# A change to a kernel

A Trainium2 kernel in raw Bass. Each change is traced through the code before it is run; then its result is given, and at the end why.

## The inputs

From the reference program:

~~~python
D_MODEL = 1024
BATCH = 1
SEQ = 512
DEPTH = 1
D_MIX = D_MODEL
A_HEADS = 8
A_HEAD_DIM = 64
A_WIDTH = A_HEADS * A_HEAD_DIM
IDX_HEADS = 8
IDX_DIM = 32
TOPK_MAX = 256
B_HEADS = 8
B_NOPE_DIM = 64
B_ROPE_DIM = 32
B_V_DIM = 64
B_WIDTH = B_HEADS * B_V_DIM
Q_LORA = 256
KV_LORA = 128
ROPE_THETA = 10000.0
Q_BLOCK = 128
DEEPNORM_ALPHA = (2 * DEPTH) ** 0.25
DEEPNORM_BETA = (8 * DEPTH) ** -0.25
LN_EPS = 1e-5
RMS_EPS = 1e-6
IN_SPLITS = (A_WIDTH, A_WIDTH, A_WIDTH, A_WIDTH, IDX_HEADS * IDX_DIM, IDX_DIM, IDX_HEADS,
             Q_LORA, KV_LORA, B_ROPE_DIM, B_WIDTH)
D_IN = sum(IN_SPLITS)
kernel_name = "hymba_dsa_mla_deepnorm_layer"
_drawn_inputs = setup_inputs
def setup_inputs(seed: int = 0) -> dict:
    key = jax.random.key(seed)
    ks = jax.random.split(key, 10)
    x = jax.random.normal(ks[0], (BATCH, SEQ, D_MODEL), jnp.float32)
    positions = jnp.broadcast_to(jnp.arange(SEQ, dtype=jnp.int32), (BATCH, SEQ))
    col_scale = jnp.concatenate([
        jnp.ones((2 * A_WIDTH,), jnp.float32),
        jnp.full((A_WIDTH,), DEEPNORM_BETA, jnp.float32),
        jnp.ones((D_IN - 3 * A_WIDTH,), jnp.float32)])
    w_in = jax.random.normal(ks[1], (DEPTH, D_MODEL, D_IN), jnp.float32) * (D_MODEL ** -0.5) * col_scale
    q_norm_g = 1.0 + 0.01 * jax.random.normal(ks[2], (DEPTH, Q_LORA), jnp.float32)
    w_uq = jax.random.normal(ks[3], (DEPTH, Q_LORA, B_HEADS * (B_NOPE_DIM + B_ROPE_DIM)), jnp.float32) * (Q_LORA ** -0.5)
    kv_norm_g = 1.0 + 0.01 * jax.random.normal(ks[4], (DEPTH, KV_LORA), jnp.float32)
    ukv_scale = jnp.concatenate([jnp.ones((B_NOPE_DIM,), jnp.float32),
                                 jnp.full((B_V_DIM,), DEEPNORM_BETA, jnp.float32)])
    w_ukv = (jax.random.normal(ks[5], (DEPTH, KV_LORA, B_HEADS, B_NOPE_DIM + B_V_DIM), jnp.float32)
             * (KV_LORA ** -0.5) * ukv_scale).reshape(DEPTH, KV_LORA, B_HEADS * (B_NOPE_DIM + B_V_DIM))
    w_out = jax.random.normal(ks[6], (DEPTH, D_MIX, D_MODEL), jnp.float32) * (D_MIX ** -0.5) * DEEPNORM_BETA
    ln_g = 1.0 + 0.01 * jax.random.normal(ks[7], (DEPTH, D_MODEL), jnp.float32)
    ln_b = 0.01 * jax.random.normal(ks[8], (DEPTH, D_MODEL), jnp.float32)
    return {"x": x, "positions": positions, "w_in": w_in, "q_norm_g": q_norm_g,
            "w_uq": w_uq, "kv_norm_g": kv_norm_g, "w_ukv": w_ukv, "w_out": w_out,
            "ln_g": ln_g, "ln_b": ln_b}
def setup_inputs(seed=0):
    import zlib
    import numpy as np
    out = dict(_drawn_inputs(seed))
    spreads = {}
    factors = {'q_norm_g': 8.0, 'w_uq': 3.33, 'kv_norm_g': 8.0, 'ln_g': 5.73, 'ln_b': 5.982}
    for name, (base, spread) in spreads.items():
        noise = np.random.default_rng([zlib.crc32(name.encode()), seed]).standard_normal(out[name].shape)
        drawn = base * np.exp(spread * noise) if base else spread * noise
        out[name] = __import__('jax').numpy.asarray(drawn.astype(out[name].dtype))
    for name, factor in factors.items():
        out[name] = (out[name] * factor).astype(out[name].dtype)
    return out
~~~

## The kernel

This version passes the check below. Parts that the changes do not touch are left out, as marked.

~~~python
import numpy as np
import concourse.bass as bass
from concourse import mybir
from contextlib import ExitStack
P = 128
SEQ, D_MODEL = 512, 1024
TT = SEQ // P
KT = D_MODEL // P
A_HEADS, A_DIM = 8, 64
A_WIDTH = A_HEADS * A_DIM
IDX_HEADS, IDX_DIM = 8, 32
TOP_K = min(256, SEQ // 4)
B_HEADS, NOPE, ROPE_D, V_DIM = 8, 64, 32, 64
# ... lines 14 to 18 left out
BANK = 512
FREQ_A, FREQ_B = A_DIM // 2, ROPE_D // 2
# ... lines 21 to 23 left out
def build(nc, x, xT, positions, freqs, w_in, q_norm_g, w_uq, kv_norm_g, w_ukv, w_out, ln_g, ln_b, out):
    f32, f32r, i32 = mybir.dt.float32, mybir.dt.float32r, mybir.dt.int32
    ACT, ALU = mybir.ActivationFunctionType, mybir.AluOpType
    c0 = 4 * A_WIDTH
    N_IDX = IDX_HEADS * IDX_DIM + IDX_DIM + IDX_HEADS
    N_LAT = Q_LORA + KV_LORA + ROPE_D
    GROUPS = [(c0, N_IDX), (c0 + N_IDX, N_LAT), (0, BANK), (A_WIDTH, BANK), (2 * A_WIDTH, BANK),
              (3 * A_WIDTH, BANK), (c0 + N_IDX + N_LAT, BANK)]
    G_IDX, G_LAT, G_Q, G_K, G_V, G_GA, G_GB = range(7)
# ... lines 33 to 37 left out
    LOADS = [(w_in_v[:, 2 * q:2 * q + 2, c:c + n], n) for c, n in GROUPS for q in range(KT // 2)]
    C_UQN = 2 * len(LOADS)
    LOADS.append((w_uq_v[:, :, 0:B_HEADS * NOPE], B_HEADS * NOPE))
    C_UQP = 2 * len(LOADS)
    LOADS.append((w_uq_v[:, :, B_HEADS * NOPE:B_HEADS * B_QK], B_HEADS * ROPE_D))
    C_UKN = 2 * len(LOADS)
    C_UKV = C_UKN + 1
    LOADS.append((w_ukv_v, BANK))
    C_OUT = 2 * len(LOADS)
    LOADS += [(w_out_v[:, k], BANK) for k in range(KT)]
# ... lines 48 to 50 left out
    def width(c):
        return LOADS[c // 2][1]
    ORDER = [3, 2, 1, 0]
    HEADS = A_HEADS
# ... lines 55 to 60 stand in the diff
        return v, m, h, (m + 1) * P
    O_AFTER = [NU_A + HEADS * (i + 1) + OT_AT - T_LAG for i in range(TT - 1)] + [NU]
    slots = []
    for u in range(NU + 1):
        if u < NU:
            slots.append(u)
        for i in range(TT):
            for b in range(2):
                if u == O_AFTER[i] + b * (i < TT - 1):
                    slots.append((i, b))
    OUT_AT = [NU_A + HEADS * (i + 1) + OT_AT + 2 for i in range(TT)]
# ... lines 72 to 77 stand in the diff
    x_hi = sb("x_hi", 0, [P, KT, SEQ], f32r)
    x_lo = sb("x_lo", 16, [P, KT, SEQ], f32r)
    qbT = sb("qbT", 0, [B_QK, B_HEADS, SEQ])
    kaT_swap = sb("kaT_swap", 178, [P, A_HEADS, SEQ], f32r)
    wo_lo_a = sb("wo_lo_a", 178, [P, KT // 2, 2, BANK], f32r)
    w_hi = sb("w_hi", 32, [P, RING, BANK], f32r)
    w_lo = sb("w_lo", 48, [P, RING, BANK], f32r)
    wo_hi = sb("wo_hi", 32, [P, KT, 2, BANK], f32r)
    w_raw = sb("w_raw", 64, [P, RING, BANK])
    qpe_tok = sb("qpe_tok", 76, [P, TT, B_HEADS * ROPE_D])
    x_res = sb("x_res", 64, [P, 2, D_MODEL])
    lng = sb("lng", 72, [P, D_MODEL])
    lnb = sb("lnb", 76, [P, D_MODEL])
    iqT = sb("iqT", 80, [P, IDX_HEADS, SEQ - P], f32r)
    ikT = sb("ikT", 92, [P, SEQ], f32r)
    latT_hi = sb("latT_hi", 80, [P, QL_T + 1, SEQ], f32r)
# ... lines 94 to 99 stand in the diff
    x_raw = sb("x_raw", 98, [P, KT, SEQ])
    iq_st = sb("iq_st", 98, [P, TT - 1, IDX_HEADS, 4, IDX_DIM])
    ik_st = sb("ik_st", 110, [P, TT, 4, IDX_DIM])
    kaT = sb("kaT", 98, [P, A_HEADS, SEQ], f32r)
    wo_lo_b = sb("wo_lo_b", 98, [P, KT // 2, 2, BANK], f32r)
    q_tok = sb("q_tok", 114, [P, TT, A_WIDTH])
    k_tok = sb("k_tok", 122, [P, TT, A_WIDTH])
    kbT = sb("kbT", 114, [B_QK, B_HEADS, SEQ])
    relu = sb("relu", 130, [P, 4, BANK])
    q_tmp = sb("q_tmp", 130, [P, 2, BANK])
    vb = sb("vb", 130, [P, TT, B_HEADS * V_DIM])
    idx_tok = sb("idx_tok", 138, [P, TT, N_IDX])
    lat_tok = sb("lat_tok", 143, [P, TT, N_LAT])
    gate = sb("gate", 138, [P, TT, D_MODEL])
# ... lines 114 to 131 stand in the diff
        return y_last if i == TT - 1 else y
    SCORE_AT = {1: 0, 2: 2 * P, 3: 5 * P}
    at = 0
    def col(n):
# ... lines 136 to 142 left out
    neg_max, row_sum, rinv = col(8), col(NU), col(HEADS)
    stats, aggr, rstd = col(24), col(3), col(1)
    minus_half, unused = col(2 * TT), col(1)
    with ExitStack() as ctx:
        ps = ctx.enter_context(nc.psum_tensor("ps", [P, 8, BANK], f32))
        acc, side = ps[:, 0:4], ps[:, 4:8]
        ps_o, ps_y, ps_s, ps_pT = ps[:, 0:2], ps[:, 2:4], ps[:, 4:6], ps[:, 6:8]
        def sem(name):
            return ctx.enter_context(nc.semaphore(name))
        x_loaded = [sem(f"x_loaded{i}") for i in range(5)]
        w_loaded = [sem(f"w_loaded{i}") for i in range(RPAIR)]
        pos_loaded, norm_g_loaded, ln_loaded = sem("pos_loaded"), sem("norm_g_loaded"), sem("ln_loaded")
        xres_loaded = [sem(f"xres_loaded{i}") for i in range(2)]
        kaT_swapped, kpe_copied, stored = sem("kaT_swapped"), sem("kpe_copied"), sem("stored")
        const_ready = sem("const_ready")
        x_hi_ready, x_lo_ready = sem("x_hi_ready"), sem("x_lo_ready")
        w_hi_ready, w_lo_ready = sem("w_hi_ready"), sem("w_lo_ready")
        warm_ready = sem("warm_ready")
        wo_hi_ready = sem("wo_hi_ready")
        wo_lo_ready = sem("wo_lo_ready")
        chunk_used = sem("chunk_used")
        acc_ready = sem("acc_ready")
        side_ready = sem("side_ready")
        acc_read = [sem(f"acc_read{i}") for i in range(4)]
        side_read = [sem(f"side_read{i}") for i in range(4)]
        trig_arg_ready, trig_ready = sem("trig_arg_ready"), sem("trig_ready")
        idx_split = sem("idx_split")
        relu_used = sem("relu_used")
        lat_ms_ready, lat_rs_ready = sem("lat_ms_ready"), sem("lat_rs_ready")
        lat_normed, lat_hi_ready = sem("lat_normed"), sem("lat_hi_ready")
        kpe_rotated, qpe_rotated = sem("kpe_rotated"), sem("qpe_rotated")
        q_step, q_rotated = sem("q_step"), sem("q_rotated")
        k_rotated = sem("k_rotated")
        a_hi_ready = sem("a_hi_ready")
        bias_ready = sem("bias_ready")
# ... lines 178 to 183 stand in the diff
        var_ready, rstd_ready = sem("var_ready"), sem("rstd_ready")
        dve_step = sem("dve_step")
        block = ctx.enter_context(nc.Block())
        F_IQ, F_IK = 0, 2 * (TT - 1)
        F_LOGIT = F_IK + 1
        F_LAT = F_LOGIT + (TT - 1) * IDX_HEADS
        F_QT = F_LAT + QL_T + 1
# ... lines 191 to 196 left out
        A_END = A_VB + TT
        A_QPET, A_KPET = A_END + 2, A_END + 6
        def seen(n):
            return 2 * (n // 4)
        def last_seen(fills, bank):
            return seen([n for n in fills if n % 4 == bank][-1]) + 2
        ACC_LAST = [last_seen([*range(A_END), A_QPET, A_QPET + 1, A_KPET], b) for b in range(4)]
        SIDE_LAST = [last_seen(range(F_END), b) for b in range(4)]
        def wait_chunk_used(eng, c):
            g, k = divmod(c, KT)
            if k < KT - 1:
                eng.wait_ge(chunk_used, (KT - 1) * g + k + 1)
            else:
                eng.wait_ge(acc_ready, TT * (g + 1))
        def wait_tok(eng, g, m):
            eng.wait_ge(acc_read[m], 2 * (g + 1))
# ... lines 213 to 218 stand in the diff
            else:
                eng.wait_ge(w_hi_ready, C_OUT + j - RING + 1)
        @block.sync
        def _(sp):
            def load(q):
                if q >= RPAIR and 2 * q < C_OUT + RING:
                    sp.wait_ge(w_lo_ready, 2 * (q - RPAIR) + 2)
                elif q >= RPAIR:
                    sp.wait_ge(w_lo_ready, C_OUT + q - RPAIR - C_OUT // 2 + 1)
                    sp.wait_ge(wo_lo_ready, q - RPAIR - C_OUT // 2 + 1)
                src, n = LOADS[q]
                s = 2 * (q % RPAIR)
                sp.dma_start(w_raw[:, s:s + 2, 0:n], src).then_inc(w_loaded[q % RPAIR], 16)
            xT_v = xT.rearrange("(k p) t -> p k t", p=P)
            for q, (a, b) in enumerate(((0, 1), (1, 2), (2, 4), (4, 6), (6, 8))):
# ... lines 234 to 243 left out
            for n in range(F_KT, F_END):
                sp.wait_ge(side_read[n % 4], seen(n) + 2)
                h = 2 * (n - F_KT)
                for a in range(2):
                    sp.dma_start(kaT_swap[A_DIM * a:A_DIM * (a + 1), h:h + 2, :].bitcast(f32),
                                 kaT[A_DIM * (1 - a):A_DIM * (2 - a), h:h + 2, :].bitcast(f32)).then_inc(kaT_swapped, 16)
# ... lines 250 to 252 left out
            sp.wait_ge(acc_read[2], ACC_LAST[2])
            sp.dma_start(kbT[NOPE:B_QK, 1:B_HEADS, :],
                         kbT[NOPE:B_QK, 0:1, :].broadcast_to([ROPE_D, B_HEADS - 1, SEQ])).then_inc(kpe_copied, 16)
# ... lines 256 to 259 left out
            sp.dma_start(lng[:, :], ln_g.broadcast_to([P, D_MODEL])).then_inc(ln_loaded, 16)
            sp.dma_start(lnb[:, :], ln_b.broadcast_to([P, D_MODEL])).then_inc(ln_loaded, 16)
# ... lines 262 to 273 left out
        def _(pool):
# ... lines 275 to 283 left out
            def rotate_queries(m):
# ... lines 285 to 288 left out
                src, t1, t2 = (v.rearrange("p (h a f) -> p h a f", a=2, f=FREQ_A)
# ... lines 290 to 293 left out
                for a in range(2):
                    pool.tensor_tensor(t1[:, :, a], src[:, :, a], cos, ALU.mult).then_inc(q_step, 1)
                    pool.tensor_tensor(t2[:, :, a], src[:, :, 1 - a], sin, ALU.mult).then_inc(q_step, 1)
                pool.wait_ge(q_step, 4 * (m + 1))
                pool.tensor_tensor(src[:, :, 0], t1[:, :, 0], t2[:, :, 0], ALU.subtract).then_inc(q_rotated, 1)
                pool.tensor_tensor(src[:, :, 1], t1[:, :, 1], t2[:, :, 1], ALU.add).then_inc(q_rotated, 1)
            for c in range(C_OUT):
# ... lines 301 to 303 left out
                pool.tensor_tensor(w_lo[:, s, 0:n], w_raw[:, s, 0:n], w_hi[:, s, 0:n], ALU.subtract).then_inc(w_lo_ready, 1)
# ... lines 305 to 308 left out
                if c in Q_ROTATE_AT:
                    rotate_queries(Q_ROTATE_AT.index(c))
            for m in range(TT):
# ... lines 312 to 316 left out
                n = B_HEADS * ROPE_D
                src, t1, t2 = (v.rearrange("p (h a f) -> p h a f", a=2, f=FREQ_B)
                               for v in (qpe_tok[:, m, :], tmp[:, 0, 0:n], tmp[:, 1, 0:n]))
                cos, sin = (trig[:, j, m, FREQ_A:NFREQ].unsqueeze(1).broadcast_to([P, B_HEADS, FREQ_B]) for j in (1, 0))
                for a in range(2):
                    pool.tensor_tensor(t1[:, :, a], src[:, :, a], cos, ALU.mult).then_inc(q_step, 1)
                    pool.tensor_tensor(t2[:, :, a], src[:, :, 1 - a], sin, ALU.mult).then_inc(q_step, 1)
# ... lines 324 to 329 stand in the diff
                wait_wo_hi(pool, c - C_OUT)
                if k == 0:
                    pool.wait_ge(scores_ready, NU_A)
                pool.tensor_tensor(wo_lo(k, 0), w_raw[:, c % RING, :], wo_hi[:, k, 0], ALU.subtract).then_inc(w_lo_ready, 1)
# ... lines 334 to 337 left out
        def _(act):
            act.dma_start(w_raw[:, 0:2, 0:N_IDX], LOADS[0][0]).then_inc(w_loaded[0], 16)
            def split_hi(c):
                n, s = width(c), c % RING
                act.wait_ge(w_loaded[(c // 2) % RPAIR], 16 * (c // 2 // RPAIR + 1))
                if c >= C_OUT:
                    k, half = divmod(c - C_OUT, 2)
                    dst = wo_hi[:, k, half]
                else:
                    dst = w_hi[:, s, 0:n]
                    if c >= RING:
                        wait_chunk_used(act, c - RING)
                act.activation(dst, w_raw[:, s, 0:n], ACT.Copy).then_inc(w_hi_ready, 1)
            def evac_group(g):
                dst = {G_IDX: idx_tok, G_LAT: lat_tok, G_Q: q_tok, G_K: k_tok, G_V: va}.get(g, gate)
                off = A_WIDTH if g == G_GB else 0
                n = GROUPS[g][1]
                if g == G_GA:
# ... lines 356 to 358 left out
                for m in range(TT):
                    act.wait_ge(acc_ready, TT * g + m + 1)
                    act.activation(dst[:, m, off:off + n], acc[:, m, 0:n],
                                   ACT.Silu if g in (G_GA, G_GB) else ACT.Copy).then_inc(acc_read[m], 2)
            for k in range(KT):
                act.wait_ge(x_loaded[k if k < 2 else 1 + k // 2], 16)
                act.activation(x_hi[:, k, :], x_raw[:, k, :], ACT.Copy).then_inc(x_hi_ready, 1)
                split_hi(k)
            def evac_idxT(n):
                act.wait_ge(side_ready, n + 1)
                if n < F_IK:
                    m, quad = divmod(n, 2)
                    dst = iqT[:, 4 * quad:4 * quad + 4, m * P:(m + 1) * P]
                else:
                    dst = ikT[:, :].rearrange("p (a b) -> p a b", a=4)
                act.activation(dst, side[:, n % 4].rearrange("p (a b) -> p a b", a=4), ACT.Copy).then_inc(side_read[n % 4], 2)
            def relu_unit(i):
                n, N = F_LOGIT + i, (2 + i // IDX_HEADS) * P
# ... lines 377 to 379 left out
                act.activation(relu[:, i % 4, 0:N], side[:, n % 4, 0:N], ACT.Relu, scale=IDX_DIM ** -0.5).then_inc(side_read[n % 4], 2)
# ... lines 381 to 387 left out
            def high_parts(first, i):
                dst, n = (qaT if first == F_QT else kaT), first + i
                act.wait_ge(side_ready, n + 1)
                for a in range(2):
                    rows = slice(A_DIM * a, A_DIM * (a + 1))
                    act.activation(dst[rows, 2 * i + a, :], side[rows, n % 4], ACT.Copy).then_inc(a_hi_ready, 1)
# ... lines 394 to 430 left out
            for m in range(TT):
                act.wait_ge(acc_ready, A_QPE + m + 1)
                act.activation(qpe_tok[:, m, :], acc[:, m, 0:B_HEADS * ROPE_D], ACT.Copy).then_inc(acc_read[m], 2)
            act.wait_ge(const_ready, 5)
            act.activation(unused, minus_half[:, 0:1], ACT.Exp)
            def evac_qpeT(j):
                quad, r = divmod(j, 2)
                act.wait_ge(acc_ready, A_END + quad + 1)
                ins = act.activation(qbT[NOPE:B_QK, 4 * quad + r, :], ps_y[32 * r:32 * r + 32, quad], ACT.Copy)
                if r == 1:
                    ins.then_inc(acc_read[2 + quad], 1)
            def exp_unit(u):
                N = unit(u)[3]
                act.wait_ge(masked_ready, u + 1)
                act.activation(probs[:, u % NPROBS, 0:N], probs[:, u % NPROBS, 0:N], ACT.Exp, bias=neg_max[:, u % 8:u % 8 + 1],
                               scale=-1.0, accum_out=row_sum[:, u:u + 1]).then_inc(probs_ready, 1)
            for first, dst in ((A_QN, qbT), (A_KN, kbT)):
                for p in range(4):
                    act.wait_ge(acc_ready, first + p + 1)
                    act.activation(dst[0:NOPE, 2 * p, :], acc[0:NOPE, p], ACT.Copy).then_inc(acc_read[p], 1)
# ... lines 451 to 453 left out
            for m in range(TT):
                act.wait_ge(acc_ready, A_VB + m + 1)
                act.activation(vb[:, m, :], acc[:, m], ACT.Copy).then_inc(acc_read[m], 2)
            def copy_probsT(u):
                N = unit(u)[3]
# ... lines 459 to 478 stand in the diff
                    evac_qpeT(u - PET_AT - 1)
                if u == PET_AT + 7:
                    act.wait_ge(acc_ready, A_END + 3)
# ... lines 482 to 489 stand in the diff
            def step(ins):
                ins.then_inc(dve_step, 1)
                count[0] += 1
                return count[0]
            def after(ins):
                dve.wait_ge(dve_step, step(ins))
            V = nc.vector
            def x_low(k):
                dve.wait_ge(x_loaded[k if k < 2 else 1 + k // 2], 16)
                dve.wait_ge(x_hi_ready, k + 1)
                V.tensor_tensor(x_lo[:, k, :], x_raw[:, k, :], x_hi[:, k, :], ALU.subtract).then_inc(x_lo_ready, 1)
# ... lines 501 to 510 left out
            after(V.tensor_copy(pos_f, pos_i[:, :]))
            for half in range(2):
                dst = ang[:, half * nt:(half + 1) * nt].rearrange("p (t f) -> p t f", t=TT)
                last = step(V.tensor_tensor(dst, pos_f.unsqueeze(2).broadcast_to([P, TT, NFREQ]),
                                            freq_sb[:, :].unsqueeze(1).broadcast_to([P, TT, NFREQ]), ALU.mult))
            dve.wait_ge(dve_step, last)
            for half in range(2):
                s = slice(half * nt, (half + 1) * nt)
                last = step(V.tensor_scalar(turns[:, s], ang[:, s], float(1 / two_pi), 0.25 * half, ALU.mult, ALU.add))
# ... lines 520 to 529 left out
            def rope(dst, src, m, heads, half, f0, wait=None):
# ... lines 531 to 551 left out
            for m in range(TT):
# ... lines 553 to 566 left out
                V.tensor_tensor(kst[:, 2:4].bitcast(f32r), k3, kst[:, 0:2], ALU.subtract).then_inc(idx_split, 1)
            dve.wait_ge(idx_split, TT)
            for m in range(TT):
                wait_tok(dve, G_LAT, m)
                for j, (a, b) in enumerate(((0, Q_LORA), (Q_LORA, Q_LORA + KV_LORA))):
                    src = lat_tok[:, m, a:b]
# ... lines 573 to 581 left out
            for m in range(TT):
                for j, (a, b) in enumerate(((0, Q_LORA), (Q_LORA, Q_LORA + KV_LORA))):
                    last = V.tensor_scalar(lat_tok[:, m, a:b], lat_tok[:, m, a:b], lat_r[:, 2 * m + j:2 * m + j + 1],
                                           None, ALU.mult).then_inc(lat_normed, 1)
# ... lines 586 to 589 left out
            for i in range((TT - 1) * IDX_HEADS):
                m, h = 1 + i // IDX_HEADS, i % IDX_HEADS
                N = (m + 1) * P
# ... lines 593 to 597 left out
                V.scalar_tensor_tensor(out=sc, in0=relu[:, i % 4, 0:N], scalar=iw[:, m * IDX_HEADS + h:m * IDX_HEADS + h + 1],
                                       in1=causal[:, SEQ - N:SEQ] if h == 0 else sc, op0=ALU.mult,
                                       op1=ALU.add).then_inc(relu_used, 1)
# ... lines 601 to 611 left out
            V.tensor_scalar(score[:, :], score[:, :], TAKEN, NEG, ALU.not_equal, ALU.mult).then_inc(bias_ready, 1)
            for t in range(QL_T + 1):
                n = F_LAT + t
                dve.wait_ge(lat_hi_ready, t + 1)
                V.scalar_tensor_tensor(out=latT_lo[:, t, :], in0=side[:, n % 4], scalar=gq[:, t:t + 1] if t < QL_T else gkv,
                                       in1=latT_hi[:, t, :], op0=ALU.mult, op1=ALU.subtract).then_inc(side_read[n % 4], 2)
# ... lines 618 to 621 left out
            for first, dst in ((F_QT, qaT), (F_KT, kaT)):
                for h in range(A_HEADS):
                    n, a = first + h // 2, h % 2
                    rows, low = slice(A_DIM * a, A_DIM * (a + 1)), slice(A_DIM * (1 - a), A_DIM * (2 - a))
                    dve.wait_ge(a_hi_ready, 2 * (n - F_QT) + a + 1)
                    ins = V.tensor_tensor(dst[low, h, :], side[rows, n % 4], dst[rows, h, :], ALU.subtract)
                    if a == 1:
                        ins.then_inc(side_read[n % 4], 2)
            def evac_qpeT(j):
# ... lines 631 to 633 left out
                if r == 1:
                    ins.then_inc(acc_read[2 + quad], 1)
            def mask_unit(u):
                v, m, h, N = unit(u)
                a = v < TT
                bias = spans[m - 1] if a and m > 0 else causal[:, SEQ - N:SEQ]
                scale = (A_DIM if a else B_QK) ** -0.5
                dve.wait_ge(scores_ready, u + 1)
                if u == 0:
                    dve.wait_ge(bias_ready, 1)
                if u >= NPROBS:
                    dve.wait_ge(transposed, slot_of[u - NPROBS] + 1)
                V.tensor_tensor_reduce(out=probs[:, u % NPROBS, 0:N], in0=ps_s[:, u % 2, 0:N], in1=bias, scale=-scale,
                                       scalar=3.0e38, op0=ALU.add, op1=ALU.min,
                                       accum_out=neg_max[:, u % 8:u % 8 + 1]).then_inc(masked_ready, 1)
            for first, dst in ((A_QN, qbT), (A_KN, kbT)):
                for p in range(4):
                    dve.wait_ge(acc_ready, first + p + 1)
                    V.tensor_copy(dst[0:NOPE, 2 * p + 1, :], acc[NOPE:P, p]).then_inc(acc_read[p], 1)
# ... lines 653 to 655 left out
            def normalise(v):
                dve.wait_ge(pv_done, HEADS * (v + 1))
                after(V.reciprocal(rinv, row_sum[:, HEADS * v:HEADS * (v + 1)]))
                V.tensor_tensor(o_norm[:, :].rearrange("p (h d) -> p h d", h=HEADS),
                                ps_o[:, v % 2].rearrange("p (h d) -> p h d", h=HEADS),
                                rinv.unsqueeze(2).broadcast_to([P, HEADS, A_DIM]), ALU.mult).then_inc(o_ps_read, 1)
            def apply_gate(v):
# ... lines 663 to 675 stand in the diff
                if j == 0:
                    dve.wait_ge(acc_ready, A_END)
                V.tensor_copy(wo_hi[:, j // 2, j % 2], w_raw[:, c % RING, :]).then_inc(wo_hi_ready, 1)
            def wo_low(k):
# ... lines 680 to 682 left out
                if k == 0:
                    dve.wait_ge(scores_ready, NU_A)
                V.tensor_tensor(wo_lo(k, 1), w_raw[:, c % RING, :], wo_hi[:, k, 1], ALU.subtract).then_inc(wo_lo_ready, 1)
            def ln_residual(i, b):
                cols, v = PIECES[i][b], y_of(i)
                src = out_ps(i, b)
# ... lines 689 to 693 left out
                V.scalar_tensor_tensor(out=v[:, cols], in0=x_res[:, i % 2, cols], scalar=ALPHA, in1=src,
                                       op0=ALU.mult, op1=ALU.add).then_inc(out_ps_read, 1)
                dve.wait_ge(out_ps_read, 2 * i + b + 1)
                n = BANK if i < TT - 1 else BANK // 2
                for a in range(cols.start // n, cols.stop // n):
                    step(V.bn_stats(stats[:, 6 * a:6 * a + 6], v[:, a * n:(a + 1) * n]))
            def ln_stats(i):
                dve.wait_ge(dve_step, count[0])
                after(V.bn_aggr(aggr[:, 0:2], stats[:, 0:12 if i < TT - 1 else 24]))
                V.tensor_scalar(aggr[:, 2:3], aggr[:, 1:2], LN_EPS, None, ALU.add).then_inc(var_ready, 1)
            def ln_centre(i, b):
# ... lines 705 to 707 left out
                step(V.scalar_tensor_tensor(out=v[:, cols], in0=v[:, cols], scalar=aggr[:, 0:1], in1=lng[:, cols],
                                            op0=ALU.subtract, op1=ALU.mult))
            def ln_scale(i, b):
# ... lines 711 to 713 left out
                V.scalar_tensor_tensor(out=v[:, cols], in0=v[:, cols], scalar=rstd, in1=lnb[:, cols],
                                       op0=ALU.mult, op1=ALU.add).then_inc(y_ready, 1)
# ... lines 716 to 718 left out
                        (u + 9, lambda: ln_centre(t, 0)), (u + 10, lambda: ln_centre(t, 1)),
                        (u + 10, lambda: ln_scale(t, 0)), (u + 11, lambda: ln_scale(t, 1))]
            for u in range(NU):
                if u >= 2:
# ... lines 723 to 732 stand in the diff
                    wo_high(u - WO_EARLY)
                if 0 <= u - NU_A < 4:
# ... lines 735 to 742 stand in the diff
                            take()
# ... lines 744 to 753 stand in the diff
                    ln_residual(t, b)
                ln_stats(t)
                for b in pieces:
                    ln_centre(t, b)
# ... lines 758 to 760 left out
        def _(pe):
            mm = nc.tensor.matmul
            def products(dst, pairs, start, stop):
                for j, (a, b) in enumerate(pairs):
                    ins = mm(dst, a, b, start=start and j == 0, stop=stop and j == len(pairs) - 1)
                return ins
            def group(g, beside=None):
                n = GROUPS[g][1]
                for k in range(KT):
                    c = KT * g + k
                    s = c % RING
                    if c == 0:
                        pe.wait_ge(x_hi_ready, 1)
                        pe.wait_ge(w_hi_ready, 1)
                        for j, (xp, wp) in enumerate(((x_hi, w_hi), (x_lo, w_hi), (x_hi, w_lo))):
                            if j > 0:
                                pe.wait_ge((x_lo_ready, w_lo_ready)[j - 1], 1)
                            for m in range(TT):
                                ins = mm(acc[:, m, 0:n], xp[:, 0, m * P:(m + 1) * P], wp[:, 0, 0:n], start=j == 0, stop=False)
# ... lines 780 to 786 left out
                    for m in range(TT):
                        if k == 0 and g > 0:
                            pe.wait_ge(acc_read[m], 2 * g)
# ... lines 790 to 803 left out
            def idx_transposes(n):
# ... lines 805 to 807 left out
                bank = fill(n)
                for j in range(4):
                    if n < F_IK:
                        m, quad = divmod(n, 2)
                        src = iq_st[:, m, 4 * quad + j].rearrange("p a d -> p (a d)")
                    else:
                        src = ik_st[:, j].rearrange("p a d -> p (a d)")
                    ins = nc.tensor.transpose(bank[:, j * P:(j + 1) * P], src, ident[:, :])
                ins.then_inc(side_ready, 1)
            def idx_logits(i):
                m, h = 1 + i // IDX_HEADS, i % IDX_HEADS
                N = (m + 1) * P
                bank = fill(F_LOGIT + i)
# ... lines 821 to 823 left out
                mm(bank[:, 0:N], iqT[:, h, (m - 1) * P:m * P], ikT[:, 0:N], start=True, stop=True).then_inc(side_ready, 1)
            def lat_transposes():
                pe.wait_ge(lat_normed, 2 * TT)
                for t in range(QL_T + 1):
                    bank = fill(F_LAT + t)
# ... lines 829 to 831 left out
            def a_transposes(first, i):
                src, bank = (q_tok if first == F_QT else k_tok), fill(first + i)
# ... lines 834 to 867 left out
            for m in range(TT):
                pe.wait_ge(acc_read[m], seen(A_QPE + m))
# ... lines 870 to 875 left out
            for p in range(4):
                pe.wait_ge(acc_read[p], seen(A_QN + p))
# ... lines 878 to 882 left out
            def scores(u):
                v, m, h, N = unit(u)
# ... lines 885 to 887 left out
                else:
                    pe.wait_ge(masked_ready, u - 1)
# ... lines 890 to 898 left out
                else:
                    if u == NU_A:
                        for p in range(4):
                            pe.wait_ge(acc_read[p], ACC_LAST[p])
                        pe.wait_ge(kpe_copied, 16)
                    ins = mm(ps_s[:, b, 0:N], qbT[:, h, t], kbT[:, h, 0:N], start=True, stop=True)
                ins.then_inc(scores_ready, 1)
# ... lines 906 to 908 left out
            for p in range(4):
                pe.wait_ge(acc_read[p], seen(A_KN + p))
                s, cols = C_UKN % RING, slice(p * P, (p + 1) * P)
                products(acc[:, p], ((w_hi[:, s, cols], latT_hi[:, QL_T, :]), (w_hi[:, s, cols], latT_lo[:, QL_T, :]),
                                     (w_lo[:, s, cols], latT_hi[:, QL_T, :])), True, True).then_inc(acc_ready, 1)
            def qpe_transposes():
                pe.wait_ge(qpe_rotated, 2 * TT)
                for quad in range(2):
                    pe.wait_ge(acc_read[2 + quad], seen(A_QPET + quad))
# ... lines 918 to 920 left out
            def kpe_transposes():
                pe.wait_ge(kpe_rotated, TT)
                pe.wait_ge(acc_read[2], seen(A_KPET))
# ... lines 924 to 926 left out
            for m in range(TT):
                pe.wait_ge(acc_read[m], seen(A_VB + m))
                s, t0 = C_UKV % RING, slice(m * P, (m + 1) * P)
                products(acc[:, m], ((latT_hi[:, QL_T, t0], w_hi[:, s, :]), (latT_hi[:, QL_T, t0], w_lo[:, s, :]),
                                     (latT_lo[:, QL_T, t0], w_hi[:, s, :])), True, True).then_inc(acc_ready, 1)
# ... lines 932 to 942 stand in the diff
                bank = slot(slot_of[u])
                pe.wait_ge(probs_ready, u + 1)
                for j in range(m + 1):
                    ins = nc.tensor.transpose(bank[:, j * P:(j + 1) * P], probs[:, u % NPROBS, j * P:(j + 1) * P], ident[:, :])
# ... lines 947 to 970 stand in the diff
            def out_products(i, a, z):
                last = i == TT - 1
                for n in range(a, z):
                    b, r = divmod(n, 3 * KT)
                    k, j = divmod(r, 3)
                    cols = PIECES[i][b]
                    half, wcols = cols.start // BANK, slice(cols.start % BANK, cols.start % BANK + cols.stop - cols.start)
                    if b == 0 and j == 0 and k in (0, KT // 2):
                        pe.wait_ge(oT_hi_ready, 2 * i + 1 + (k > 0))
                        pe.wait_ge(oT_lo_ready, 2 * i + 1 + (k > 0))
# ... lines 981 to 983 left out
                            pe.wait_ge(wo_lo_ready, KT)
                    if r == 0:
                        if last:
# ... lines 987 to 993 stand in the diff
                            pe.wait_ge(out_ps_read, 2 * i - 1 + b)
                    o, w = ((0, wo_hi[:, k, half]), (0, wo_lo(k, half)), (1, wo_hi[:, k, half]))[j]
                    ins = mm(out_ps(i, b), oT[i % 2][:, o, k, :], w[:, wcols], start=(r == 0), stop=(r == 3 * KT - 1))
                    if r == 3 * KT - 1:
                        ins.then_inc(out_ps_ready, 1)
            oT = (oT0, oT1)
            NSTEP = 6 * KT
            per = NSTEP // HEADS
            for u in range(NU + PV_LAG):
                if 2 <= u < NU:
                    scores(u)
                if 0 <= u - T_LAG < NU:
                    transposes(u - T_LAG)
                if u - PV_LAG >= 0:
                    outputs(u - PV_LAG)
# ... lines 1009 to 1012 left out
                i, j = divmod(u - NU_A, HEADS)
                if 0 < i < TT and OT_AT <= j < OT_AT + 2:
                    o_transposes(i - 1, j - OT_AT)
                for t in range(TT - 1):
                    if 0 <= u - OUT_AT[t] < HEADS:
                        out_products(t, per * (u - OUT_AT[t]), per * (u - OUT_AT[t] + 1))
            done = per * (NU + PV_LAG - OUT_AT[TT - 2])
            out_products(TT - 2, done, NSTEP - LAST_STEPS)
            for b in range(2):
                o_transposes(TT - 1, b)
            out_products(TT - 2, NSTEP - LAST_STEPS, NSTEP)
            out_products(TT - 1, 0, 3 * KT * len(PIECES[TT - 1]))
# ... lines 1025 to 1031 stand in the diff
WO_EARLY, WO_LATE = 12, 36
Q_ROTATE_AT = [28, 33, 38, 43]
def kernel(**inputs):
    import concourse.bacc as bacc
# ... lines 1036 to 1038 left out
    uq = a["w_uq"][0].reshape(Q_LORA, B_HEADS, B_QK)
    ukv = a["w_ukv"][0].reshape(KV_LORA, B_HEADS, NOPE + V_DIM)
    def parts(w, n):
        return np.concatenate([w[:, :, :n].reshape(w.shape[0], -1), w[:, :, n:].reshape(w.shape[0], -1)], axis=1)
    freqs = np.concatenate([np.float32(10000.0) ** (-np.arange(0, d, 2, dtype=np.float32) / np.float32(d))
                            for d in (A_DIM, ROPE_D)]).astype(np.float32)
# ... lines 1045 to 1065 left out
~~~

## The check

Each version is built for the chip and then run in the instruction-level simulator with its race detector on. The run must end, and the outputs must be finite and agree with the reference within bounds. A version can fail by a data race, a semaphore race, a deadlock, NaN or inf, wrong values, a read of memory that it has not written, or a refusal by the build. The simulator fills memory that was never written with NaN and refuses most reads of bytes that still belong to an earlier tile.

## Change 1, to the kernel above

~~~diff
--- before.py
+++ after.py
@@ -55,6 +55,7 @@
     NU_A = TT * HEADS
     NU = 2 * NU_A
     NPASS = 2 * TT
+    NPAIR = TT * B_HEADS // 2
     def unit(u):
         v, h = divmod(u, HEADS)
         m = ORDER[v % TT]
@@ -72,6 +73,9 @@
     PIECES = [[slice(0, BANK), slice(BANK, D_MODEL)]] * (TT - 1) + [[slice(0, BANK), slice(BANK, BANK + BANK // 2),
                                                                     slice(BANK + BANK // 2, D_MODEL)]]
     slot_of = {x: n for n, x in enumerate(slots)}
+    VB_ORDER = [0, 1, 3, 2]
+    PAIR_AT = {NU_A + 2 * g + 2 + PV_LAG: g for g in range(NPAIR) if NU_A + 2 * g + 2 + PV_LAG < NU}
+    PAIRS_LATE = NPAIR - len(PAIR_AT)
     base = -(-nc.sbuf_base // 64) * 64
     def sb(name, kib, shape, dt=f32):
         return nc.alloc_sbuf_tensor_at(name, shape, dt, offset=base + int(kib * 1024))
@@ -94,6 +98,7 @@
     latT_lo = sb("latT_lo", 86, [P, QL_T + 1, SEQ], f32r)
     oT0 = sb("oT0", 80, [P, 2, KT, P], f32r)
     o_norm = sb("o_norm", 92, [P, A_WIDTH])
+    obT = sb("obT", 92, [P, B_HEADS // 2, P])
     tmp = sb("tmp", 94, [P, 2, BANK])
     y = sb("y", 94, [P, D_MODEL])
     y_last = sb("y_last", 0, [P, D_MODEL])
@@ -114,18 +119,22 @@
     warm = sb("warm", 154, [P, P])
     va = sb("va", 154, [P, TT, A_WIDTH])
     qaT = sb("qaT", 162, [P, A_HEADS, SEQ], f32r)
-    oT1 = sb("oT1", 162, [P, 2, KT, P], f32r)
+    oT1 = sb("oT1", 24, [P, 2, KT, P], f32r)
+    probsT_b = sb("probsT_b", 162, [P, 3, 2, BANK], f32r)
+    vb_parts = [sb(f"vb_parts{j}", kib, [P, B_HEADS // 2, 4, V_DIM], f32r) for j, kib in enumerate((174, 196, 130, 88))]
     probs = sb("probs", 16, [P, NPROBS, BANK])
     trig_tmp = sb("trig_tmp", 178, [P, 2, 2 * TT * NFREQ])
     probsT = sb("probsT", 26, [P, 3, BANK])
     causal = sb("causal", 194, [P, SEQ])
     score = sb("score", 196, [P, (2 + 3 + 4) * P])
+    half_sum = sb("half_sum", 200, [P, 2, 2, P])
     trig = sb("trig", 200.5, [P, 2, TT, NFREQ])
     ident = sb("ident", 202, [P, P])
     kpe_tok = sb("kpe_tok", 202.5, [P, TT, ROPE_D])
     small = sb("small", 203, [P, 256])
     pos_i = sb("pos_i", 204, [P, TT], i32)
     freq_sb = sb("freq_sb", 204.25, [P, NFREQ])
+    crossed = sb("crossed", 204.5, [P, 2, P])
     def wo_lo(k, half):
         return (wo_lo_a if k < KT // 2 else wo_lo_b)[:, k % (KT // 2), half]
     def y_of(i):
@@ -178,6 +187,10 @@
         scores_ready, masked_ready, probs_ready = sem("scores_ready"), sem("masked_ready"), sem("probs_ready")
         transposed, probsT_copied = sem("transposed"), sem("probsT_copied")
         pv_done = sem("pv_done")
+        probsT_lo_ready = sem("probsT_lo_ready")
+        vb_hi_ready, vb_lo_dve, vb_lo_pool = sem("vb_hi_ready"), sem("vb_lo_dve"), sem("vb_lo_pool")
+        pair_read, pair_crossed, pair_merged = sem("pair_read"), sem("pair_crossed"), sem("pair_merged")
+        gate_scaled, obT_ready = sem("gate_scaled"), sem("obT_ready")
         o_ps_read, o_ready = sem("o_ps_read"), sem("o_ready")
         oT_hi_ready, oT_lo_ready = sem("oT_hi_ready"), sem("oT_lo_ready")
         out_ps_ready, out_ps_read, y_ready = sem("out_ps_ready"), sem("out_ps_read"), sem("y_ready")
@@ -213,6 +226,8 @@
         def out_ps(i, b):
             bank = (ps_s[:, 0], ps_s[:, 1], ps_o[:, 0])[b] if i == TT - 1 else ps_y[:, b]
             return bank[:, 0:PIECES[i][b].stop - PIECES[i][b].start]
+        def pair_done(g):
+            return NU_A + 2 * (g + 1)
         def wait_wo_hi(eng, j):
             if j < RING:
                 eng.wait_ge(wo_hi_ready, j + 1)
@@ -324,6 +339,10 @@
                 pool.wait_ge(q_step, 4 * (TT + m + 1))
                 pool.tensor_tensor(src[:, :, 0], t1[:, :, 0], t2[:, :, 0], ALU.subtract).then_inc(qpe_rotated, 1)
                 pool.tensor_tensor(src[:, :, 1], t1[:, :, 1], t2[:, :, 1], ALU.add).then_inc(qpe_rotated, 1)
+            for n, j in enumerate((3, 2)):
+                pool.wait_ge(vb_hi_ready, VB_ORDER.index(j) + 1)
+                pool.tensor_tensor(vb_parts[j][:, :, 1:3], vb[:, j, :].rearrange("p (q a d) -> p q a d", a=2, d=V_DIM),
+                                   vb_parts[j][:, :, 0:4:3], ALU.subtract).then_inc(vb_lo_pool, 1)
             for k in range(KT):
                 c = C_OUT + 2 * k
                 pool.wait_ge(w_loaded[(c // 2) % RPAIR], 16 * (c // 2 // RPAIR + 1))
@@ -459,20 +478,45 @@
                 act.wait_ge(transposed, slot_of[u] + 1)
                 if u >= 3:
                     act.wait_ge(pv_done, u - 2)
-                act.activation(probsT[:, u % 3, 0:N], ps_pT[:, slot_of[u] % 2, 0:N], ACT.Copy).then_inc(probsT_copied, 1)
+                dst = probsT[:, u % 3, 0:N] if u < NU_A else probsT_b[:, u % 3, 0, 0:N]
+                act.activation(dst, ps_pT[:, slot_of[u] % 2, 0:N], ACT.Copy).then_inc(probsT_copied, 1)
             def copy_oT_hi(i, b):
                 n = slot_of[i, b]
                 if i >= 2 and b == 0:
                     act.wait_ge(out_ps_ready, 2 * (i - 1))
-                act.wait_ge(transposed, n + 1)
-                act.activation((oT0, oT1)[i % 2][:, 0, 4 * b:4 * b + 4, :],
-                               ps_pT[:, n % 2].rearrange("p (a b) -> p a b", a=4), ACT.Copy).then_inc(oT_hi_ready, 1)
+                if b == 0:
+                    act.wait_ge(transposed, n + 1)
+                    src = ps_pT[:, n % 2].rearrange("p (a b) -> p a b", a=4)
+                else:
+                    act.wait_ge(obT_ready, i + 1)
+                    src = obT[:, :, :]
+                act.activation((oT0, oT1)[i % 2][:, 0, 4 * b:4 * b + 4, :], src, ACT.Copy).then_inc(oT_hi_ready, 1)
+            def vb_high(n):
+                j = VB_ORDER[n]
+                if n == 0:
+                    act.wait_ge(scores_ready, NU_A)
+                    act.wait_ge(masked_ready, NU_A)
+                if j == 2:
+                    act.wait_ge(vb_lo_dve, 2)
+                act.activation(vb_parts[j][:, :, 0:4:3], vb[:, j, :].rearrange("p (q a d) -> p q a d", a=2, d=V_DIM),
+                               ACT.Copy).then_inc(vb_hi_ready, 1)
+            def cross_pair(g):
+                act.wait_ge(pair_read, g + 1)
+                if g >= 2:
+                    act.wait_ge(pair_merged, 2 * (g - 1))
+                act.activation(crossed[0:V_DIM, g % 2], half_sum[V_DIM:P, g % 2, 0], ACT.Copy).then_inc(pair_crossed, 1)
+                act.activation(crossed[V_DIM:P, g % 2], half_sum[0:V_DIM, g % 2, 1], ACT.Copy).then_inc(pair_crossed, 1)
             for u in range(NU + T_LAG):
                 if u >= T_LAG:
                     copy_probsT(u - T_LAG)
                 i, j = divmod(u - NU_A, HEADS)
-                if 0 < i < TT and OT_AT <= j < OT_AT + 2:
-                    copy_oT_hi(i - 1, j - OT_AT)
+                if 0 < i < TT and j == OT_AT:
+                    copy_oT_hi(i - 1, 0)
+                if 0 < i < TT and j == OT_AT + 2:
+                    copy_oT_hi(i - 1, 1)
+                g = PAIR_AT.get(u - 1)
+                if g is not None:
+                    cross_pair(g)
                 if 2 <= u < NU:
                     exp_unit(u)
                 if 0 <= u - PET_AT - 1 < 4:
@@ -482,8 +526,15 @@
                     act.activation(kbT[NOPE:B_QK, 0, :], ps_y[0:ROPE_D, 0], ACT.Copy).then_inc(acc_read[2], 2)
                 if 0 <= u - WO_LATE < RING:
                     split_hi(C_OUT + RING + u - WO_LATE)
-            for b in range(2):
-                copy_oT_hi(TT - 1, b)
+                if u == NU_A:
+                    for n in range(TT - 1):
+                        vb_high(n)
+                if u == NU_A + 1:
+                    vb_high(TT - 1)
+            copy_oT_hi(TT - 1, 0)
+            for g in range(NPAIR - PAIRS_LATE, NPAIR):
+                cross_pair(g)
+            copy_oT_hi(TT - 1, 1)
         @block.vector
         def _(dve):
             count = [0]
@@ -663,13 +714,51 @@
                 m = ORDER[v % TT]
                 cols = slice(A_WIDTH * (v // TT), A_WIDTH * (v // TT + 1))
                 dve.wait_ge(o_ps_read, v + 1)
-                wait_tok(dve, G_GB if v >= TT else G_GA, m)
+                wait_tok(dve, G_GA, m)
                 V.tensor_tensor(gate[:, m, cols], o_norm[:, :], gate[:, m, cols], ALU.mult).then_inc(o_ready, 1)
             def copy_oT_lo(i, b):
                 dst = (oT0, oT1)[i % 2]
                 dve.wait_ge(oT_hi_ready, 2 * i + b + 1)
-                V.tensor_tensor(dst[:, 1, 4 * b:4 * b + 4, :], ps_pT[:, slot_of[i, b] % 2].rearrange("p (a b) -> p a b", a=4),
-                                dst[:, 0, 4 * b:4 * b + 4, :], ALU.subtract).then_inc(oT_lo_ready, 1)
+                src = ps_pT[:, slot_of[i, b] % 2].rearrange("p (a b) -> p a b", a=4) if b == 0 else obT[:, :, :]
+                V.tensor_tensor(dst[:, 1, 4 * b:4 * b + 4, :], src, dst[:, 0, 4 * b:4 * b + 4, :],
+                                ALU.subtract).then_inc(oT_lo_ready, 1)
+            def probs_low(u):
+                N, w = unit(u)[3], u % 3
+                dve.wait_ge(probsT_copied, u + 1)
+                V.tensor_tensor(probsT_b[:, w, 1, 0:N], ps_pT[:, slot_of[u] % 2, 0:N], probsT_b[:, w, 0, 0:N],
+                                ALU.subtract).then_inc(probsT_lo_ready, 1)
+            def vb_low(n):
+                j = VB_ORDER[n]
+                dve.wait_ge(vb_hi_ready, n + 1)
+                V.tensor_tensor(vb_parts[j][:, :, 1:3], vb[:, j, :].rearrange("p (q a d) -> p q a d", a=2, d=V_DIM),
+                                vb_parts[j][:, :, 0:4:3], ALU.subtract).then_inc(vb_lo_dve, 1)
+            def read_pair(g):
+                dve.wait_ge(pv_done, pair_done(g))
+                bank = ps_o[:, g % 2].rearrange("p (h a t) -> p h a t", h=2, a=2)
+                if g >= 2:
+                    dve.wait_ge(pair_merged, 2 * (g - 1))
+                V.tensor_tensor(half_sum[:, g % 2], bank[:, :, 0], bank[:, :, 1], ALU.add).then_inc(pair_read, 1)
+            def merge_pair(g):
+                dve.wait_ge(pair_crossed, 2 * (g + 1))
+                if g % 4 == 0 and g > 0:
+                    dve.wait_ge(oT_lo_ready, 2 * (g // 4))
+                for a in range(2):
+                    rows = slice(V_DIM * a, V_DIM * (a + 1))
+                    V.tensor_tensor(obT[rows, g % 4], half_sum[rows, g % 2, a], crossed[rows, g % 2],
+                                    ALU.add).then_inc(pair_merged, 1)
+            def scale_gate(v):
+                m = ORDER[v % TT]
+                dve.wait_ge(probs_ready, HEADS * (v + 1))
+                after(V.reciprocal(rinv, row_sum[:, HEADS * v:HEADS * (v + 1)]))
+                wait_tok(dve, G_GB, m)
+                g3 = gate[:, m, A_WIDTH:].rearrange("p (h d) -> p h d", h=HEADS)
+                V.tensor_tensor(g3, g3, rinv.unsqueeze(2).broadcast_to([P, HEADS, V_DIM]), ALU.mult).then_inc(gate_scaled, 1)
+            def gate_obT(i):
+                n = slot_of[i, 1]
+                dve.wait_ge(transposed, n + 1)
+                dve.wait_ge(pair_merged, 8 * (i + 1))
+                V.tensor_tensor(obT[:, :, :], obT[:, :, :], ps_pT[:, n % 2].rearrange("p (a b) -> p a b", a=4),
+                                ALU.mult).then_inc(obT_ready, 1)
             def wo_high(j):
                 c = C_OUT + j
                 dve.wait_ge(w_loaded[(c // 2) % RPAIR], 16 * (c // 2 // RPAIR + 1))
@@ -723,10 +812,16 @@
                     mask_unit(u)
                 v, j = divmod(u, HEADS)
                 i = v - TT
-                if v > 0 and j == PV_LAG:
+                if 0 < v <= TT and j == PV_LAG:
                     normalise(v - 1)
-                if v > 0 and j == (PV_LAG + 1 if v <= TT else PV_LAG):
+                if 0 < v <= TT and j == PV_LAG + 1:
                     apply_gate(v - 1)
+                if v > TT and j == 2:
+                    scale_gate(v - 1)
+                if u - T_LAG >= NU_A:
+                    probs_low(u - T_LAG)
+                if NU_A < u <= NU_A + 2:
+                    vb_low(u - NU_A - 1)
                 if 0 <= u - PET_AT - 1 < 4:
                     evac_qpeT(u - PET_AT - 1)
                 if 0 <= u - WO_EARLY < RING:
@@ -735,8 +830,16 @@
                     wo_low(u - NU_A)
                 if 0 <= u - WO_LATE - 3 < RING and (u - WO_LATE - 3) % 2 == 0:
                     wo_low(4 + (u - WO_LATE - 3) // 2)
-                if 0 < i and OT_AT <= j < OT_AT + 2:
-                    copy_oT_lo(i - 1, j - OT_AT)
+                if 0 < i and j == OT_AT:
+                    copy_oT_lo(i - 1, 0)
+                if 0 < i and j == OT_AT + 1:
+                    gate_obT(i - 1)
+                if 0 < i and j == OT_AT + 2:
+                    copy_oT_lo(i - 1, 1)
+                if u in PAIR_AT:
+                    read_pair(PAIR_AT[u])
+                if u - 1 in PAIR_AT:
+                    merge_pair(PAIR_AT[u - 1])
                 for t in range(TT - 2):
                     for at_u, take in ln_schedule(t):
                         if at_u == u:
@@ -744,10 +847,15 @@
             for at_u, take in ln_schedule(TT - 3):
                 if at_u >= NU:
                     take()
-            normalise(NPASS - 1)
-            apply_gate(NPASS - 1)
-            for b in range(2):
-                copy_oT_lo(TT - 1, b)
+            for u in range(NU, NU + T_LAG):
+                probs_low(u - T_LAG)
+            scale_gate(NPASS - 1)
+            copy_oT_lo(TT - 1, 0)
+            for g in range(NPAIR - PAIRS_LATE, NPAIR):
+                read_pair(g)
+                merge_pair(g)
+            gate_obT(TT - 1)
+            copy_oT_lo(TT - 1, 1)
             for t in range(TT - 2, TT):
                 pieces = range(len(PIECES[t]))
                 for b in pieces:
@@ -932,11 +1040,13 @@
             def slot(n):
                 if n < 2:
                     pe.wait_ge(side_read[2 + n], SIDE_LAST[2 + n])
-                elif isinstance(slots[n - 2], int):
+                elif not isinstance(slots[n - 2], int):
+                    i, b = slots[n - 2]
+                    pe.wait_ge(*((oT_lo_ready, 2 * i + 1), (obT_ready, i + 1))[b])
+                elif slots[n - 2] < NU_A:
                     pe.wait_ge(probsT_copied, slots[n - 2] + 1)
                 else:
-                    i, b = slots[n - 2]
-                    pe.wait_ge(oT_lo_ready, 2 * i + b + 1)
+                    pe.wait_ge(probsT_lo_ready, slots[n - 2] - NU_A + 1)
                 return ps_pT[:, n % 2]
             def transposes(u):
                 v, m, h, N = unit(u)
@@ -947,24 +1057,43 @@
                 ins.then_inc(transposed, 1)
             def outputs(u):
                 v, m, h, N = unit(u)
-                if h == 0:
-                    if v < 2:
-                        pe.wait_ge(acc_read[v], ACC_LAST[v])
+                if v < TT:
+                    if h == 0:
+                        if v < 2:
+                            pe.wait_ge(acc_read[v], ACC_LAST[v])
+                        else:
+                            pe.wait_ge(o_ps_read, v - 1)
+                        if v == 0:
+                            for t in range(TT):
+                                wait_tok(pe, G_V, t)
+                    pe.wait_ge(probsT_copied, u + 1)
+                    for j in range(m + 1):
+                        ins = mm(ps_o[:, v % 2, h * A_DIM:(h + 1) * A_DIM], probsT[:, u % 3, j * P:(j + 1) * P],
+                                 va[:, j, h * A_DIM:(h + 1) * A_DIM], start=(j == 0), stop=(j == m))
+                    ins.then_inc(pv_done, 1)
+                    return
+                g, a = divmod(u - NU_A, 2)
+                if a == 0:
+                    if g < 2:
+                        pe.wait_ge(o_ps_read, TT - 1 + g)
                     else:
-                        pe.wait_ge(o_ps_read, v - 1)
-                    if v == 0:
-                        for t in range(TT):
-                            wait_tok(pe, G_V, t)
-                pe.wait_ge(probsT_copied, u + 1)
-                vals = va if v < TT else vb
+                        pe.wait_ge(pair_read, g - 1)
+                    if g == 0:
+                        pe.wait_ge(vb_lo_dve, 2)
+                        pe.wait_ge(vb_lo_pool, 2)
+                pe.wait_ge(probsT_lo_ready, u - NU_A + 1)
                 for j in range(m + 1):
-                    ins = mm(ps_o[:, v % 2, h * A_DIM:(h + 1) * A_DIM], probsT[:, u % 3, j * P:(j + 1) * P],
-                             vals[:, j, h * A_DIM:(h + 1) * A_DIM], start=(j == 0), stop=(j == m))
+                    ins = mm(ps_o[:, g % 2, 2 * P * a:2 * P * (a + 1)],
+                             vb_parts[j][:, h // 2, 2 * a:2 * a + 2].rearrange("p a d -> p (a d)"),
+                             probsT_b[:, u % 3, :, j * P:(j + 1) * P], start=(j == 0), stop=(j == m))
                 ins.then_inc(pv_done, 1)
             def o_transposes(i, b):
                 m = ORDER[i]
                 bank = slot(slot_of[i, b])
-                pe.wait_ge(o_ready, TT + i + 1)
+                if b == 0:
+                    pe.wait_ge(o_ready, i + 1)
+                else:
+                    pe.wait_ge(gate_scaled, i + 1)
                 for j in range(4):
                     ins = nc.tensor.transpose(bank[:, j * P:(j + 1) * P], gate[:, m, (4 * b + j) * P:(4 * b + j + 1) * P], ident[:, :])
                 ins.then_inc(transposed, 1)
@@ -987,7 +1116,7 @@
                             if b < 2:
                                 pe.wait_ge(masked_ready, NU)
                             else:
-                                pe.wait_ge(o_ps_read, NPASS - 1)
+                                pe.wait_ge(pair_read, NPAIR - 1)
                         elif i == 0:
                             pe.wait_ge(acc_read[2 + b], ACC_LAST[2 + b])
                         else:
@@ -1025,7 +1154,7 @@
 LAST_STEPS = 6
 NWARM = 9
 T_LAG, PV_LAG = 2, 4
-NPROBS = 5
+NPROBS = 4
 OT_AT = 5
 QT_AT, KT_AT = 4, 4
 PET_AT = 8
~~~

### Trace

1. Hunks in order.
 - `NPAIR` = 4*8/2 = 16.
 - `VB_ORDER = [0, 1, 3, 2]`; `PAIR_AT` maps u = 38+2g (below 64) to g, so g = 0..12 and `PAIRS_LATE` = 3.
 - SBUF: `obT` at 92; `oT1` moved to 24; `probsT_b` at 162 (12 KiB); `vb_parts0..3` at 174, 196, 130, 88 (4 KiB each); `half_sum` at 200 (2 KiB); `crossed` at 204.5 (1 KiB).
 - New semaphores: `probsT_lo_ready`, `vb_hi_ready`, `vb_lo_dve`, `vb_lo_pool`, the three `pair_*`, `gate_scaled`, `obT_ready`.
 - `pair_done(g)` = 32+2(g+1).
 - Pool: low parts of `vb` for j = 3, 2 before the `wo_lo` loop.
 - ACT: `copy_probsT` writes `probsT_b` for u ≥ 32; new `vb_high`, `cross_pair`; `copy_oT_hi` for b = 1 reads `obT`; new loop positions.
 - DVE: `probs_low`, `vb_low`, `read_pair`, `merge_pair`, `scale_gate`, `gate_obT`, with loop positions and tail.
 - PE: `slot` waits, `outputs` split by pass, `o_transposes` waits, final bank wait on `pair_read`.
 - `NPROBS` 5 to 4.

2. SBUF overlays. `qaT` spans 162–178, so `probsT_b` (162–174) and `vb_parts0` (174–178) lie on it. Can ACT write before the last A score reads it? `vb_high(0)` has `act.wait_ge(scores_ready, NU_A)`, and `probsT_b` is written later on ACT. `vb_parts1` (196–200) lies on `score`; its last readers are the A masks, covered by `act.wait_ge(masked_ready, NU_A)`. `vb_parts3` (88–92) lies on `latT_lo`; its last reads are the A_VB products, and ACT has already waited `acc_ready, A_VB + m + 1` to evacuate `vb`.

3. `vb_parts2` at 130–134 lies on `vb[:,0]` and `vb[:,1]` (2 KiB each). Are both consumed before it is written? It is written last (n = 3), after `if j == 2: act.wait_ge(vb_lo_dve, 2)`. The two DVE subtractions read j = 0 and 1, each after its `vb_hi_ready`. The memory order is therefore right, but ACT now waits for DVE in the middle of its loop; step 6 tests that.

4. `oT1` at 24–32 lies on `probsT` (26–32); `probs` with four slots ends at 16+8 = 24. `probsT` is used only for u < 32, last read by PE `outputs(31)` at u = 35, and `oT1` is first written around u = 53 after a `transposed` wait on a later PE transpose. TensorE matmuls complete in program order per the Trainium skill's TensorE page, so this closes. `half_sum` (200–202) covers the last 0.5 KiB of `score` and `trig`; DVE writes it at u = 38 after `pv_done`, which follows PE's `qpe_rotated` wait and the A masks. `crossed` ends at 205.5 KiB past `base`; the old top was `freq_sb` at 204.4375. The Trainium skill's SBUF page gives about 208 KiB usable; `base` is not printed as a number, so the total cannot be formed.

5. Operand legality. The PE product has a stationary of 128 columns (`2a:2a+2` by 64), a moving operand of 2*128 = 256 columns, and output `ps_o[:, g%2, 256a:256(a+1)]`, inside one 2 KiB bank. Each `start` in the bank clears `has_written` over the whole bank, but the a = 0 group has stopped by then, so its data stay. `half_sum` reads two PSUM tensors in one DVE instruction: `bank[:, :, 0]` and `bank[:, :, 1]`. The PSUM page says a VectorE instruction may take at most one tensor input from PSUM; given two, the second reads as zeros with no error on the chip. This is a real fault in `read_pair` at u = 38: either the build refuses it, or the simulator may compute or zero it; the Trainium skill names no build refusal. By contrast `probs_low`, `gate_obT` and `copy_oT_lo` take at most one PSUM input each. ACT `crossed` copies move 64 partitions between halves, both starting on quadrant boundaries, and `merge_pair` keeps both inputs on the same rows.

6. ACT and DVE around u = 32..34. ACT:
 - u = 32: `copy_probsT(30)`, `exp_unit(32)`, then `vb_high(0)`, `(1)`, `(2)`, raising `vb_hi_ready` to 3.
 - u = 33: `copy_probsT(31)`, `exp_unit(33)`, then `if u == NU_A + 1: vb_high(TT - 1)`, which is n = 3, j = 2, so it waits `vb_lo_dve` ≥ 2.
 - u = 34: `copy_probsT(32)`, which would bring `probsT_copied` to 33.

 DVE:
 - u = 33: `mask_unit(33)`; `u - T_LAG` = 31 < 32, so no `probs_low`; then `vb_low(0)`, giving `vb_lo_dve` = 1.
 - u = 34: `mask_unit(34)`; then `if u - T_LAG >= NU_A: probs_low(u - T_LAG)` runs with 32 and waits `dve.wait_ge(probsT_copied, u + 1)`, that is 33; only after it comes `vb_low(1)`, which would give `vb_lo_dve` = 2.

 Does any other instruction supply either count? `probsT_copied` is raised only in `copy_probsT`, once per unit, in order; at this point it stands at 32 (units 0..31). `vb_lo_dve` is raised only in `vb_low`; Pool raises the separate `vb_lo_pool`. So ACT at u = 33 waits for DVE's `vb_low(1)`, and DVE at u = 34 waits for ACT's u = 34 copy. Each queue is in order (the PSUM page calls ScalarE and VectorE strict FIFO), so neither passes its wait. The cycle is closed on every schedule.

7. Is that point reached? PE at u = 33: `transposes(31)` has `probs_ready` 32 from ACT's u = 31, and its slot waits for `probsT_copied` of unit 29, done at ACT u = 31. PE `scores(34)` needs `masked_ready` 33, which DVE gave at u = 32. `mask_unit(34)` with `NPROBS = 4` waits for transposes of unit 30, issued at PE u = 32. So the smaller ring does not stop earlier, and both engines arrive at the cycle. Pool stands at `vb_hi_ready` 4 and joins the stall; its third-index subtraction (count 3) has passed.

8. Remaining places. `PAIR_AT` u = 38 and `cross_pair` at ACT u = 39 meet DVE `merge_pair` at u = 39, in matching order. The tail alternates `read_pair`, `cross_pair`, `merge_pair` with `pair_merged` waits of 2(g-1), which PE's `pair_read, g - 1` permits. For `slot` after a B unit, PE waits `probsT_lo_ready`, correctly covering DVE's read of the bank. None of these lies before u = 34.

9. Weighing. The first fault met in execution is the mutual wait of step 6: ACT's `vb_high(3)` on `vb_lo_dve` 2, and DVE's `probs_low(32)` on `probsT_copied` 33, placed one line ahead of `vb_low(1)`. It is certain from printed lines. The double PSUM input of step 5 lies later at run time, and would come first only if the builder refuses it. No data race was found ahead of the stall. The forecast is a deadlock.

Verdict before the run: it deadlocks (chance of passing: 3 in 100).

### Result

The version was refused by the build.

~~~text
AssertionError: tensor_tensor: in0 and in1 cannot both be in PSUM; an instruction reads at most one non-scalar input from PSUM (copy one to SBUF first)
  line 1192, in kernel: build(nc, out=out, **aps)
  line 538, in build: @block.vector
  line 840, in _: read_pair(PAIR_AT[u])
  line 740, in read_pair: V.tensor_tensor(half_sum[:, g % 2], bank[:, :, 0], bank[:, :, 1], ALU.add).then_inc(pair_read, 1)
~~~

## Trying a fix

Step 5 found it: line 740 in `read_pair` gives `tensor_tensor` two `ps_o` inputs. One half must enter SBUF first, with a wait before the add. Step 6's mutual wait is mended too, and so is a tail cycle: `outputs(62)` needs `pair_read` 14, behind `copy_oT_lo(TT - 1, 0)`.

~~~diff
--- before.py
+++ after.py
@@ -738,5 +738,6 @@
                 if g >= 2:
                     dve.wait_ge(pair_merged, 2 * (g - 1))
-                V.tensor_tensor(half_sum[:, g % 2], bank[:, :, 0], bank[:, :, 1], ALU.add).then_inc(pair_read, 1)
+                after(V.tensor_copy(half_sum[:, g % 2], bank[:, :, 1]))
+                V.tensor_tensor(half_sum[:, g % 2], bank[:, :, 0], half_sum[:, g % 2], ALU.add).then_inc(pair_read, 1)
             def merge_pair(g):
                 dve.wait_ge(pair_crossed, 2 * (g + 1))
@@ -819,8 +820,8 @@
                 if v > TT and j == 2:
                     scale_gate(v - 1)
+                if NU_A < u <= NU_A + 2:
+                    vb_low(u - NU_A - 1)
                 if u - T_LAG >= NU_A:
                     probs_low(u - T_LAG)
-                if NU_A < u <= NU_A + 2:
-                    vb_low(u - NU_A - 1)
                 if 0 <= u - PET_AT - 1 < 4:
                     evac_qpeT(u - PET_AT - 1)
@@ -851,8 +852,8 @@
                 probs_low(u - T_LAG)
             scale_gate(NPASS - 1)
-            copy_oT_lo(TT - 1, 0)
             for g in range(NPAIR - PAIRS_LATE, NPAIR):
                 read_pair(g)
                 merge_pair(g)
+            copy_oT_lo(TT - 1, 0)
             gate_obT(TT - 1)
             copy_oT_lo(TT - 1, 1)
~~~

The add now has one PSUM input, and `after` orders the copy before it. `vb_low(1)` releases ACT before `probs_low(32)` waits for ACT. In the tail `read_pair(13)` releases `outputs(62)`; PE then reaches the transpose that `copy_oT_hi(TT - 1, 0)` awaits. The extra `dve_step` increments remain in order with `count`. The left-out lines, the unprinted SBUF base and the new overlays remain risks, but the printed orders close, so a pass is more likely than not. Chance of passing: 76 in 100.

The patched version passed the check.

The run confirms that the three edits together pass; none was tested alone, and the patched version was not run on a chip. The patch cures the refused addition and breaks both cycles without undoing the change. It adds one instruction per pair: a copy, and a wait for it, now precede each addition. Moving `vb_high(TT - 1)` in the ACT loop to `NU_A + 2`, after `copy_probsT(32)`, would also have broken step 6's cycle.

## Why change 1 failed

The rule that decides the refusal is on the Trainium skill's PSUM page: a VectorE instruction takes at most one tensor input from PSUM. It counts inputs, not banks, so two halves of one bank still break it. The operands are checked when the instruction is written, before any wait matters. Before the change, `normalise` read one PSUM tensor, with `rinv` in SBUF as the other input.

The refusal hid two waits in a circle, which the code shows though no run reached them. The rule for both is that an engine's queue is in order, so an increment placed behind a wait cannot help to satisfy that wait. In the tail, PE issues `o_transposes(TT - 1, 0)` after `outputs(62)`. DVE therefore has to issue `read_pair(13)` before it waits for the ACT copy that depends on those transposes.

On a chip. The build refuses this version, so no program exists and nothing reaches a chip.

The trace in hindsight. Step 5 found the deciding line and the rule, then left open whether the build would refuse it. Step 9 ranked it behind the stall, saying it "would come first only if the builder refuses it". The two plain PSUM operands are fixed in the printed text, and a refusal by the build comes before any run. A certain breach of an operand rule should have outranked a fault that needs the program to run.

The mutual wait of step 6 recounts correctly from the code, but the refused version never ran, so it was not observed. Step 8 is wrong that the waits of the tail are permitted. It checked `pair_read` against PE but not the order in the DVE tail, where `read_pair(13)` stood behind `copy_oT_lo(TT - 1, 0)`. That is a second cycle, also not observed. The patched version reorders both places and passes, which agrees with the recount but does not show by a run that either reorder was needed.

To carry over. When a change adds a VectorE instruction with two tensor inputs, trace each input to its memory: two from PSUM break the operand rule (the PSUM page excepts the `MATCH_VALUE_LOAD` pairs), and a breach that the build refuses is to be ranked before any fault that needs the program to run.
